# A change to a kernel

A Trainium2 kernel in raw Bass. Each change is traced through the code before it is run; then its result is given, and at the end why.

## The inputs

From the reference program:

~~~python
D_MODEL = 1024
BATCH = 1
SEQ = 1024
DEPTH = 2
N_META = 16
N_MIXERS = 2
N_ATTN_LAYERS = (DEPTH + N_MIXERS - 1) // N_MIXERS
N_REC_LAYERS = DEPTH // N_MIXERS
HEAD_DIM = 128
N_Q_HEADS = D_MODEL // HEAD_DIM
N_KV_HEADS = 2
GROUP = N_Q_HEADS // N_KV_HEADS
ATTN_IN = (N_Q_HEADS + 2 * N_KV_HEADS) * HEAD_DIM
WINDOW = 128
ATTN_BLOCK = 128
ROPE_THETA = 10000.0
REC_HEAD_DIM = 128
N_REC_HEADS = D_MODEL // REC_HEAD_DIM
REC_IN = 5 * D_MODEL
REC_CHUNK = 64
D_FF = 4 * D_MODEL
EPS = 1e-6
kernel_name = "hybrid_swa_hgrn2_meta_encoder"
_drawn_inputs = setup_inputs
def setup_inputs(seed: int = 0) -> dict:
    key = jax.random.key(seed)
    ks = jax.random.split(key, 16)
    nrm = lambda k, shape, scale: jax.random.normal(k, shape, jnp.float32) * scale
    return {
        "x": nrm(ks[0], (BATCH, SEQ, D_MODEL), 1.0),
        "meta_tokens": nrm(ks[1], (N_META, D_MODEL), 1.0),
        "mix_norm_w": 1.0 + nrm(ks[2], (DEPTH, D_MODEL), 0.02),
        "mlp_norm_w": 1.0 + nrm(ks[3], (DEPTH, D_MODEL), 0.02),
        "attn_w_in": nrm(ks[4], (N_ATTN_LAYERS, D_MODEL, ATTN_IN), D_MODEL ** -0.5),
        "attn_w_out": nrm(ks[5], (N_ATTN_LAYERS, N_Q_HEADS * HEAD_DIM, D_MODEL), (N_Q_HEADS * HEAD_DIM) ** -0.5),
        "attn_q_norm_w": 1.0 + nrm(ks[6], (N_ATTN_LAYERS, HEAD_DIM), 0.02),
        "attn_k_norm_w": 1.0 + nrm(ks[7], (N_ATTN_LAYERS, HEAD_DIM), 0.02),
        "attn_sink": nrm(ks[8], (N_ATTN_LAYERS, N_Q_HEADS), 0.5),
        "rec_w_in": nrm(ks[9], (N_REC_LAYERS, D_MODEL, REC_IN), D_MODEL ** -0.5),
        "rec_w_out": nrm(ks[10], (N_REC_LAYERS, D_MODEL, D_MODEL), D_MODEL ** -0.5),
        "rec_lb_fwd": nrm(ks[11], (DEPTH, D_MODEL), 0.5),
        "rec_lb_bwd": nrm(ks[12], (DEPTH, D_MODEL), 0.5),
        "rec_out_norm_w": 1.0 + nrm(ks[13], (N_REC_LAYERS, REC_HEAD_DIM), 0.02),
        "mlp_w_up": nrm(ks[14], (DEPTH, D_MODEL, D_FF), D_MODEL ** -0.5),
        "mlp_w_down": nrm(ks[15], (DEPTH, D_FF, D_MODEL), D_FF ** -0.5),
    }
def setup_inputs(seed=0):
    import zlib
    import numpy as np
    out = dict(_drawn_inputs(seed))
    spreads = {}
    factors = {'mix_norm_w': 4.807,
     'attn_q_norm_w': 8.0,
     'attn_k_norm_w': 8.0,
     'attn_sink': 8.0,
     'rec_lb_fwd': 5.987,
     'rec_lb_bwd': 5.963,
     'rec_out_norm_w': 20.901,
     'mlp_norm_w': 7.107}
    for name, (base, spread) in spreads.items():
        noise = np.random.default_rng([zlib.crc32(name.encode()), seed]).standard_normal(out[name].shape)
        drawn = base * np.exp(spread * noise) if base else spread * noise
        out[name] = __import__('jax').numpy.asarray(drawn.astype(out[name].dtype))
    for name, factor in factors.items():
        out[name] = (out[name] * factor).astype(out[name].dtype)
    return out
~~~

## The kernel

This version passes the check below. Parts that the changes do not touch are left out, as marked.

~~~python
from contextlib import ExitStack
import numpy as np
import concourse.bass as bass
from concourse import mybir
F32 = mybir.dt.float32
F32R = mybir.dt.float32r
U8 = mybir.dt.uint8
ALU = mybir.AluOpType
ACT = mybir.ActivationFunctionType
AX = mybir.AxisListType
P = 128
D = 1024
SEQ = 1024
META = 16
L = SEQ + META
KT = D // P
HEADS = 8
KV = 2
GROUP = HEADS // KV
FF = 4 * D
FF_GROUPS = FF // D
BLOCKS = SEQ // P
EPS = 1e-6
MASKED = -1e30
# ... lines 25 to 31 stand in the diff
OUT_TILES = KT
T_QKV = 0
T_ATT_OUT = T_QKV + QKV_TILES
T_MLP0 = T_ATT_OUT + OUT_TILES
MLP_TILES = FF_GROUPS * 2 * KT
T_REC = T_MLP0 + MLP_TILES
REC_TILES = HEADS * 5
T_REC_OUT = T_REC + REC_TILES
T_MLP1 = T_REC_OUT + OUT_TILES
T_END = T_MLP1 + MLP_TILES
C_QKV = 0
C_ATT_OUT = C_QKV + 3 * QKV_TILES
C_MLP0 = C_ATT_OUT + 3 * OUT_TILES
C_REC = C_MLP0 + 3 * MLP_TILES
HEAD_CHUNKS = 12
C_REC_OUT = C_REC + HEADS * HEAD_CHUNKS
C_MLP1 = C_REC_OUT + 2 * OUT_TILES
REC_V, REC_Q, REC_G, REC_FF, REC_FB = range(5)
REC_PARTS = [(1, ALL_CHUNKS), (0, REAL_CHUNKS), (4, REAL_CHUNKS), (2, ALL_CHUNKS), (3, REAL_CHUNKS)]
# ... lines 51 to 71 left out
def build_trunk(nc, x, meta_tokens, mix_norm_w, mlp_norm_w, attn_w_in, attn_w_out, attn_q_norm_w,
# ... lines 73 to 75 left out
    with ctx:
# ... lines 77 to 94 left out
        ones = at("ones", [P, P], F32, region(P * W4))
# ... lines 96 to 105 left out
        sink = small("sink", [P, HEADS])
        neg_sink = small("neg_sink", [P, HEADS])
        eps = small("eps", [P, 1])
        q_inv = small("q_inv", [P, BLOCKS + 1, HEADS])
        out_gain = small("out_gain", [P, 1])
        lb_tab = small("lb_tab", [P, 2, 2, HEADS])
        lb_max = small("lb_max", [P, 2, HEADS])
        lb = small("lb", [P, 2, HEADS])
        lb_rest = small("lb_rest", [P, 2, HEADS])
# ... lines 115 to 126 left out
        qT = at("qT", [P, HEADS, L], F32, reg_b)
# ... lines 128 to 146 left out
        o_rec = at("o_rec", [P, HEADS, SEQ], F32, reg_a)
        rec_space = {"a": [reg_a + HEADS * SEQ * W4, reg_a + 16 * ROW], "c": [reg_c + ROW, reg_c + 4 * ROW]}
# ... lines 149 to 157 left out
        queries = rec("a", "queries", [P, 2, SEQ])
        r_v = rec("a", "r_v", [P, L])
        r_q = rec("a", "r_q", [P, SEQ])
        r_vtok = rec("a", "r_vtok", [P, BLOCKS, P])
        k_tok = rec("a", "k_tok", [P, BLOCKS, P])
        meta_key = rec("a", "meta_key", [P, META])
        meta_gate = rec("a", "meta_gate", [P, META])
        gates = rec("c", "gates", [P, L + SEQ])
# ... lines 166 to 168 left out
        states = at("states", [P, 2, BLOCKS, P], F32, reg_a + HEADS * SEQ * W4)
        o_square = k_tok
        sig = at("sig", [P, 512], F32, scratch_at)
        out_tm = at("out_tm", [P, 2, BLOCKS, P], F32, reg_a)
        acc = ctx.enter_context(nc.psum_tensor("acc", [P, 2, 512], F32))
        work = ctx.enter_context(nc.psum_tensor("work", [P, 6, 512], F32))
        def sem(name):
            return ctx.enter_context(nc.semaphore(name))
# ... lines 177 to 210 left out
        masked = sem("masked")
        max_ready = sem("max_ready")
        exp_done = sem("exp_done")
        p_turned = sem("p_turned")
        p_copied = sem("p_copied")
        pv_done = sem("pv_done")
        o_scaled = sem("o_scaled")
        o_turned = sem("o_turned")
        o_hi_ready = sem("o_hi_ready")
        o_ready = sem("o_ready")
        hid_sq = sem("hid_sq")
        hid_hi_ready = sem("hid_hi_ready")
        hid_lo_ready = sem("hid_lo_ready")
        lb_ready = sem("lb_ready")
        lb_exp = sem("lb_exp")
        rec_raw = sem("rec_raw")
        rec_sig = sem("rec_sig")
        rec_part = sem("rec_part")
# ... lines 229 to 234 stand in the diff
        out_stored = [sem("out_stored0"), sem("out_stored1")]
        dve_step = sem("dve_step")
        act_step = sem("act_step")
        def hold(eng, s, value):
            if isinstance(value, int) and value <= 0:
                return
            eng.wait_ge(s, value)
            if not isinstance(value, int):
                eng.sem_inc(held, 1)
        class Steps:
            def __init__(self, eng, s):
                self.eng, self.s, self.n, self.used = eng, s, 0, 0
            def __call__(self, ins):
                ins.then_inc(self.s, 1)
                self.n = self.n + 1
                self.used += 1
                hold(self.eng, self.s, self.n)
            def loop(self, i, per):
# ... lines 253 to 258 left out
        def w_tile(w, row0, col):
            return w[row0:row0 + D, :][:, bass.ds(col, P)].rearrange("(k p) n -> p k n", p=P) \
                if isinstance(row0, int) else w[bass.ds(row0, D), :][:, bass.ds(col, P)].rearrange("(k p) n -> p k n", p=P)
        def tile_bank(e, j):
            return (e + j) % 2 if isinstance(e, int) else j % 2
        class QueryBlock:
            def __init__(self, unit, tiles_before, index, queries, col, key_col, keys, v_block, tiles, mask_col):
                self.unit = unit
                self.tiles_before = tiles_before
                self.index, self.queries, self.col = index, queries, col
# ... lines 269 to 278 left out
        def attention_steps(eng, do, step=None, per=0):
            def two(before, b, following):
                do((before, 1) if before else None, (b, 0), (b, 1), (following, 0) if following else None)
                do((b, 0), (b, 1), (following, 0) if following else None, (following, 1) if following else None)
            do(None, None, (META_QUERIES, 0), (META_QUERIES, 1))
            two(None, META_QUERIES, FIRST_BLOCK)
            two(META_QUERIES, FIRST_BLOCK, inner_block(1))
            with eng.Fori(1, BLOCKS - 2) as n:
                if step:
                    step.loop(n - 1, per)
                two(inner_block(n - 1), inner_block(n), inner_block(n + 1))
            if step:
                step.end(BLOCKS - 3, per)
            two(inner_block(BLOCKS - 3), inner_block(BLOCKS - 2), LAST_BLOCK)
            two(inner_block(BLOCKS - 2), LAST_BLOCK, None)
            do((LAST_BLOCK, 1), None, None, None)
        V_TURNED, DIAG_DONE, PAIR_DONE = 0, 1, 2
        KF_TURNED, SF_DONE, KB_TURNED, SB_DONE, OUT_DONE, SQ_SUMMED = 9, 10, 11, 12, 13, 14
        PE_EVENTS = 15
# ... lines 298 to 304 stand in the diff
        gate_f, gate_b = gates[:, META:META + SEQ], gates[:, L:L + SEQ]
        def on_pe(eng, head, event):
            hold(eng, r_pe, head * PE_EVENTS + event + 1)
        def on_act(eng, head, event):
            hold(eng, r_act, head * ACT_EVENTS + event + 1)
        def on_dve(eng, head, event):
            hold(eng, r_dve, head * DVE_EVENTS + event + 1)
# ... lines 312 to 334 stand in the diff
                        m = tr(blocks_of(0, b), r_v[:, META + b * P:META + (b + 1) * P], ident[:])
# ... lines 336 to 341 stand in the diff
                        mm(blocks_of(4, b), keys[:, 0, b * P:(b + 1) * P], qs, start=True, stop=False)
                        m = mm(blocks_of(4, b), keys[:, 1, b * P:(b + 1) * P], qs, start=False, stop=True)
                    m.then_inc(r_pe, 1)
                if 1 <= k <= LEVELS:
                    lv = k - 1
                    if lv > 0:
                        on_dve(pe, head, WIDENED + lv - 1)
                    if lv == 1:
                        on_act(pe, head, META_STATE)
                    for side, key_row in ((0, 1), (1, 0)):
                        for b in range(BLOCKS):
                            m = mm(work[:, 2 * (lv % 2) + side, b * (P // 2):(b + 1) * (P // 2)],
                                   keys[:, key_row, b * P:(b + 1) * P],
                                   half(queries[:, side], side, 1 << lv)[:, b], start=True, stop=True)
                    m.then_inc(r_pe, 1)
                if k == 8:
                    on_dve(pe, head, WIDENED + LEVELS - 1)
                    for b in range(BLOCKS - 1):
                        m = tr(blocks_of(2, b), keys[:, 0, b * P:(b + 1) * P], ident[:])
                    m.then_inc(r_pe, 1)
                if k == 9:
                    on_act(pe, head, KF_COPIED)
                    for b in range(BLOCKS - 1):
                        m = mm(blocks_of(4, b), k_tok[:, b], r_vtok[:, b], start=True, stop=True)
                    m.then_inc(r_pe, 1)
                    on_dve(pe, head, LEVELS_DONE)
                    for b in range(1, BLOCKS):
                        m = tr(blocks_of(0, b), keys[:, 1, b * P:(b + 1) * P], ident[:])
                    m.then_inc(r_pe, 1)
                if k == 10:
                    on_act(pe, head, KB_COPIED)
                    for b in range(1, BLOCKS):
                        m = mm(blocks_of(2, b), k_tok[:, b], r_vtok[:, b], start=True, stop=True)
                    m.then_inc(r_pe, 1)
                if k == 11:
                    on_dve(pe, head, SB_SCANNED)
                    for b in range(BLOCKS):
                        mm(blocks_of(4, b), r_vtok[:, b], pair_w[:, b], start=True, stop=False)
                        m = mm(blocks_of(4, b), states[:, 0, b], queries[:, 1, b * P:(b + 1) * P], start=False,
                               stop=b == BLOCKS - 1)
                        if b < BLOCKS - 1:
# ... lines 383 to 404 stand in the diff
            def widen(g_f, g_b, k_f, k_b, q_f, q_b, m, event):
                def sides(v):
                    return v.rearrange("p (n two m) -> p n two m", two=2, m=m)
                n = g_f.shape[1] // (2 * m)
                wide = [P, n, m]
                gf, gb = sides(g_f), sides(g_b)
                for v, side, g in ((k_f, 0, gf), (k_b, 1, gb), (q_f, 1, gf), (q_b, 0, gb)):
                    if v is not None:
                        s = sides(v)[:, :, side, :]
                        ins = tt(s, s, g[:, :, 1 - side, 0:1].to_broadcast(wide), ALU.mult)
                if event:
                    ins.then_inc(r_dve, 1)
                    on_dve(dve, *event)
                else:
                    step(ins)
                if k_b is not None:
                    tt(gb[:, :, 0, 0:1], gb[:, :, 0, 0:1], gb[:, :, 1, 0:1], ALU.mult)
                step(tt(gf[:, :, 0, 0:1], gf[:, :, 0, 0:1], gf[:, :, 1, 0:1], ALU.mult))
            def ops(head, k):
                if k == 0:
# ... lines 425 to 435 stand in the diff
                    on_pe(dve, head, DIAG_DONE)
                    on_act(dve, head, META_STATE)
                    nc.vector.tensor_copy(pair_w[:, 0:4].rearrange("p b t -> p (b t)"), work[:, 4])
                    step(nc.vector.tensor_copy(pair_w[:, 4:8].rearrange("p b t -> p (b t)"), work[:, 5]))
                    dve.sem_inc(r_dve, 1)
                if 1 <= k <= LEVELS:
                    lv = k - 1
                    on_pe(dve, head, PAIR_DONE + lv)
                    widen(gate_f, gate_b, keys[:, 0], keys[:, 1], queries[:, 1], queries[:, 0], 1 << lv,
                          (head, WIDENED + lv))
                    mw = 1 << lv
                    nodes = P // (2 * mw)
                    for side in range(2):
                        ins = nc.vector.copy_predicated(
                            half(pair_w[:].rearrange("p b t -> p (b t)"), side, mw),
                            level_mask[:, lv, side].rearrange("p (n m) -> p n m", m=mw).unsqueeze(1)
                            .to_broadcast([P, BLOCKS, nodes, mw]),
                            work[:, 2 * (lv % 2) + side].rearrange("p (b n m) -> p b n m", n=nodes, m=mw))
                    step(ins)
                if k == LEVELS:
                    nc.vector.tensor_copy(block_decay[:, 0], gate_f.rearrange("p (b t) -> p b t", t=P)[:, :, 0])
                    step(nc.vector.tensor_copy(block_decay[:, 1], gate_b.rearrange("p (b t) -> p b t", t=P)[:, :, 0]))
                    dve.sem_inc(r_dve, 1)
                if k == 9:
                    on_pe(dve, head, SF_DONE)
                    step(nc.vector.tensor_copy(states[:, 0, 0], meta_state[:]))
                    for b in range(BLOCKS - 1):
                        step(stt(states[:, 0, b + 1], states[:, 0, b], block_decay[:, 0, b:b + 1],
                                 work[:, 4 + b // 4, b % 4 * P:(b % 4 + 1) * P], ALU.mult, ALU.add))
                    dve.sem_inc(r_dve, 1)
                if k == 10:
                    on_pe(dve, head, SB_DONE)
                    step(nc.vector.tensor_copy(states[:, 1, BLOCKS - 2], work[:, 3, 3 * P:4 * P]))
                    for b in range(BLOCKS - 2, 0, -1):
# ... lines 470 to 483 stand in the diff
                z, scale = acc[:, k % 2, 0:wd], inv_rms[:, off:off + wd]
                o_view = o_rec[:, bass.ds(head, 1)].rearrange("p a t -> p (a t)")
                dst = {REC_V: r_v[:, off:off + wd], REC_Q: r_q[:, off - META:off - META + wd],
                       REC_G: o_view[:, off - META:off - META + wd] if part == REC_G else None,
                       REC_FF: gates[:, off:off + wd], REC_FB: gates[:, L - META + off:L - META + off + wd]}[part]
                tt(dst, z, scale, ALU.mult).then_inc(acc_free, 1)
                if part == REC_V:
                    return
                hold(dve, rec_sig, head * 9 + k - 2)
                if part in (REC_Q, REC_G):
                    step(tt(dst, dst, sig[:, 0:wd], ALU.mult))
# ... lines 495 to 509 stand in the diff
                tt(b_lo[:, n, META:], o_rec[:, n], b_hi[:, n, META:].bitcast(F32), ALU.subtract).then_inc(o_split, 1)
            step(tt(lb_max[:], lb_tab[:, :, 0], lb_tab[:, :, 1], ALU.max))
            for row in range(2):
                step(tt(lb_tab[:, :, row], lb_tab[:, :, row], lb_max[:], ALU.subtract))
            dve.sem_inc(lb_ready, 1)
            dve.wait_ge(lb_exp, 1)
            step(tt(lb_max[:], lb_tab[:, :, 0], lb_tab[:, :, 1], ALU.add))
            step(nc.vector.reciprocal(lb_max[:], lb_max[:]))
            step(tt(lb[:], lb_tab[:, :, 1], lb_max[:], ALU.mult))
            step(ts(lb_rest[:], lb[:], -1.0, 1.0, ALU.mult, ALU.add))
            head_loop(dve, slots, step, REC_STEPS)
        def act_recurrence(act):
            fn = nc.scalar.activation
            def ops(head, k):
                if k == 0:
                    on_pe(act, head, V_TURNED)
                    fn(meta_tok[0:META, 0:2].rearrange("p b t -> p (b t)"), work[0:META, 2, 0:2 * P], ACT.Copy)
                    fn(r_vtok[:].rearrange("p b t -> p (b t)"), work[:, 0:2].rearrange("p b t -> p (b t)"),
                       ACT.Copy).then_inc(r_act, 1)
                if k == 1:
                    on_pe(act, head, DIAG_DONE)
                    fn(meta_state[:], work[:, 3, 0:P], ACT.Copy).then_inc(r_act, 1)
                if k == 8:
                    on_pe(act, head, KF_TURNED)
                    fn(k_tok[:, 0:4].rearrange("p b t -> p (b t)"), work[:, 2], ACT.Copy)
                    fn(k_tok[:, 4:7].rearrange("p b t -> p (b t)"), work[:, 3, 0:3 * P], ACT.Copy).then_inc(r_act, 1)
                if k == 9:
                    on_pe(act, head, KB_TURNED)
                    fn(k_tok[:, 1:4].rearrange("p b t -> p (b t)"), work[:, 0, P:], ACT.Copy)
                    fn(k_tok[:, 4:8].rearrange("p b t -> p (b t)"), work[:, 1], ACT.Copy).then_inc(r_act, 1)
                if k == 11:
# ... lines 541 to 550 stand in the diff
                    return
                hold(act, acc_free, C_REC + head * HEAD_CHUNKS + k + 3)
                if part in (REC_Q, REC_G):
                    src = r_q[:, off - META:off - META + wd] if part == REC_Q else \
                        o_rec[:, bass.ds(head, 1), off - META:off - META + wd].rearrange("p a t -> p (a t)")
                    fn(sig[:, 0:wd], src, ACT.Sigmoid).then_inc(rec_sig, 1)
                else:
                    at0 = off if part == REC_FF else L - META + off
                    g = gates[:, at0:at0 + wd]
# ... lines 560 to 577 stand in the diff
               ACT.Exp).then_inc(lb_exp, 1)
            head_loop(act, slots)
        @block.sync
        def _(sp):
            for k in range(KT):
                sp.dma_start(x_tm[:, :, k * P:(k + 1) * P],
                             x[0, :, k * P:(k + 1) * P].rearrange("(b p) f -> p b f", p=P)).then_inc(x_loaded[k], 16)
            def load(t, slot, src):
                hold(sp, w_lo_ready, t + 1)
                sp.dma_start(w_raw[:, slot], src).then_inc(raw_loaded[slot], 16)
            def load_pairs(t0, w, row0, tiles):
                with sp.Fori(0, tiles // 2) as i:
                    for j in range(2):
                        load(t0 + i * 2 + j, j, w_tile(w, row0, i * (2 * P) + j * P))
            def load_mlp(t0, layer):
                with sp.Fori(0, FF_GROUPS) as g:
                    with sp.Fori(0, KT // 2) as i:
                        for j in range(2):
# ... lines 596 to 604 left out
            if LAYERS > 1:
                with sp.Fori(0, HEADS // 2) as i:
# ... lines 607 to 620 left out
        def _(pool):
            nc.gpsimd.memset(ones[:], 1.0).then_inc(ones_ready, 1)
            nc.gpsimd.memset(eps[:], EPS).then_inc(ones_ready, 1)
            pool.sem_inc(w_lo_ready, 2)
# ... lines 625 to 634 left out
        def _(pe):
            mm, tr = nc.tensor.matmul, nc.tensor.transpose
            def weights(t):
                hold(pe, w_lo_ready, t + 3)
            def product(c, bank, slot, hi, lo, off, n):
                hold(pe, acc_free, c + 1)
                for k in range(KT):
                    for w, a in ((w_hi, hi), (w_hi, lo), (w_lo, hi)):
                        m = mm(acc[:, bank, 0:n], w[:, slot, k], a[:, k, off:off + n],
                               start=(k == 0 and w is w_hi and a is hi), stop=(k == KT - 1 and w is w_lo))
# ... lines 645 to 653 left out
            def rms_sum(n, chunks):
                pe.wait_ge(x_ready, 1 + KT * (n + 1))
                for j, (off, width) in enumerate(chunks):
                    mm(work[:, j, 0:width], ones[:], sum_sq[:, off:off + width], start=True,
# ... lines 658 to 686 left out
            def q_squares(n):
                hold(pe, q_sq_ready, n + 1)
                hold(pe, q_sq_taken, n)
                for b in range(BLOCKS):
                    mm(work[:, 3, b:b + 1], square[:, META + b * P:META + (b + 1) * P], ones[:, 0:1],
                       start=True, stop=True)
                mm(work[0:META, 3, BLOCKS:BLOCKS + 1], square[:, 0:META], ones[:, 0:1],
                   start=True, stop=True).then_inc(q_sq_summed, 1)
            def k_squares(n):
                pe.wait_ge(q_sq_ready, n + 1)
                pe.wait_ge(q_sq_taken, n)
                for j, (off, width) in enumerate(ALL_CHUNKS):
                    m = mm(work[:, j, 0:width], ones[:], square[:, off:off + width], start=True, stop=True)
# ... lines 700 to 703 left out
            with pe.Fori(1, HEADS // 2) as i:
# ... lines 705 to 725 left out
            def scores(b, g):
                nq = b.queries
                hold(pe, q_staged, b.unit + g + 1)
                hold(pe, masked, b.unit + g)
                for hd in range(GROUP):
                    lhs = q_block[:, hd, 0:nq]
                    mm(work[0:nq, hd, 0:META], lhs, kT[:, g, 0:META], start=True, stop=True)
                    m = mm(work[0:nq, hd, META:b.width], lhs, kT[:, g, bass.ds(b.key_col, b.keys)],
                           start=True, stop=True)
                m.then_inc(scores_done, 1)
            def turn_output(b, g):
                nq = b.queries
# ... lines 738 to 742 left out
            def outputs(b, g):
                probs, nq = (probs0, probs1)[g], b.queries
# ... lines 745 to 756 left out
                for hd in range(GROUP):
                    for j in range(b.tiles):
                        n = META if j == 0 else P
                        v = v_meta[:, g * P:(g + 1) * P] if j == 0 else \
                            v_tok[:, bass.ds(b.v_block + (j - 1), 1), g * P:(g + 1) * P].rearrange("p b d -> p (b d)")
                        m = mm(acc[0:nq, 0, hd * P:(hd + 1) * P], p_keys[0:n, j, hd, 0:nq], v,
# ... lines 763 to 771 left out
            pe.sem_inc(p_copied, 2)
# ... lines 773 to 795 left out
        def _(dve):
            step = Steps(dve, dve_step)
            tt, ts, stt = nc.vector.tensor_tensor, nc.vector.tensor_scalar, nc.vector.scalar_tensor_tensor
            dve.sem_inc(acc_free, 2)
            dve.sem_inc(w_used, 2)
            def product_done(c, last):
                hold(dve, acc_done, c + 1)
                if last:
                    dve.sem_inc(w_used, 1)
            dve.sem_inc(x_ready, 1)
            def split_input(n, w, which, lo, hi, off, width):
                hold(dve, x_hi_ready, n + 1)
                stt(lo[:, bass.ds(which, 1), off:off + width], h[:, bass.ds(which, 1), off:off + width],
                    norm_w[:, w, bass.ds(which, 1)], hi[:, bass.ds(which, 1), off:off + width].bitcast(F32),
                    ALU.mult, ALU.subtract)
                hold(dve, square_ready, n + 1)
                tt(sum_sq[:, off:off + width], sum_sq[:, off:off + width], square[:, off:off + width],
                   ALU.add).then_inc(x_ready, 1)
                hold(dve, x_ready, n + 2)
            def rms_inverse(n, chunks):
                for j, (off, width) in enumerate(chunks):
                    dve.wait_ge(rms_root, n + j + 1)
                    step(nc.vector.reciprocal(inv_rms[:, off:off + width], inv_rms[:, off:off + width]))
            def add_to_h(which, c, bank, off, width, last):
                product_done(c, last)
                hs = h[:, bass.ds(which, 1), off:off + width].rearrange("p a n -> p (a n)")
                tt(hs, hs, acc[:, bank, 0:width], ALU.add).then_inc(acc_free, 1)
            def project_out(c0, n0, w, lo, hi, chunks, split):
# ... lines 824 to 827 left out
                with dve.Fori(0, KT // 2) as i:
                    for j in range(2):
# ... lines 830 to 832 left out
                        if split is not None:
                            dve.sem_inc(h_ready, 1)
                        if split:
                            split_input(n0 + i * 2 + j, w, i * 2 + j, lo, hi, off, width)
            def mlp(c0, n0, w, z_hi, z_lo, x_lo, x_hi, chunks, split):
# ... lines 838 to 840 left out
                def group(g):
                    with dve.Fori(0, KT // 2) as i:
                        for j in range(2):
                            for q, (off, wd) in enumerate(chunks):
# ... lines 845 to 847 left out
                                stt(hidden[:, s, 0:wd], acc[:, s, 0:wd], 0.0, inv_rms[:, off:off + wd], ALU.max,
                                    ALU.mult).then_inc(acc_free, 1)
                                hold(dve, hid_hi_ready, done + g * (KT * m) + n + 1)
                                zs = bass.ds(i * 2 + j, 1)
                                tt(z_lo[:, zs, off:off + wd].rearrange("p a n -> p (a n)"), hidden[:, s, 0:wd],
# ... lines 853 to 865 left out
            def head_out(c, s):
                for q, (off, wd) in enumerate(ALL_CHUNKS):
                    product_done(c + q, q == 2)
                    tt(raw[:, s, off:off + wd], acc[:, (s * 3 + q) % 2, 0:wd], inv_rms[:, off:off + wd],
                       ALU.mult).then_inc(acc_free, 1)
                hold(dve, acc_free, c + 5)
                dve.sem_inc(raw_ready, 1)
            def rotate(n, s, dst, which):
                hold(dve, swap_done, n * 32 + 32)
                step(stt(swapped[:, s], swapped[:, s], qk_gain[:, which, 1:2], sin, ALU.mult, ALU.mult))
                step(stt(dst, raw[:, s], qk_gain[:, which, 0:1], cos, ALU.mult, ALU.mult))
                step(tt(dst, dst, swapped[:, s], ALU.add))
                dve.sem_inc(rope_done, 1)
            def take_q_sum(n):
                hold(dve, q_sq_summed, n + 1)
                nc.vector.tensor_copy(q_inv[:, 0:BLOCKS, bass.ds(n, 1)],
                                      work[:, 3, 0:BLOCKS].rearrange("p (b a) -> p b a", a=1))
                step(nc.vector.tensor_copy(q_inv[0:META, BLOCKS, bass.ds(n, 1)], work[0:META, 3, BLOCKS:BLOCKS + 1]))
                dve.sem_inc(q_sq_taken, 1)
            def norm_k(n):
                dve.wait_ge(k_root, n - 7)
                step(nc.vector.reciprocal(square[:], square[:]))
                step(tt(kT[:, n - 8], kT[:, n - 8], square[:], ALU.mult))
                dve.sem_inc(q_sq_taken, 1)
            step(nc.vector.memset(q_inv[:], 1.0))
            dve.wait_ge(rope_loaded, 16)
            qh = lambda n: qT[:, bass.ds(n, 1)].rearrange("p a n -> p (a n)")
# ... lines 893 to 897 left out
            with dve.Fori(1, HEADS // 2) as i:
# ... lines 899 to 903 left out
            step.end(HEADS // 2 - 1, 8)
# ... lines 905 to 910 left out
            for g in range(KV):
                for q, (off, wd) in enumerate(ALL_CHUNKS):
                    product_done(30 + 3 * g + q, q == 2)
                    tt(vT[:, g, off:off + wd], acc[:, (3 * g + q) % 2, 0:wd], inv_rms[:, off:off + wd],
                       ALU.mult).then_inc(acc_free, 1)
                if g == 0:
                    norm_k(9)
            dve.sem_inc(q_inv_ready, 1)
            dve.wait_ge(q_inv_ready, 2)
            step(nc.vector.reciprocal(q_inv[:], q_inv[:]))
            step(ts(q_inv[:], q_inv[:], float(P) ** -0.5, None, ALU.mult))
            dve.sem_inc(q_inv_ready, 1)
            dve.wait_ge(band_loaded, 16)
            def soft_max(b, g):
                probs, nq, w = (probs0, probs1)[g], b.queries, b.width
                hold(dve, scores_done, b.unit + g + 1)
                hold(dve, pv_done, b.unit + (g - 1))
                for hd in range(GROUP):
                    ins = nc.vector.tensor_tensor_reduce(
                        probs[0:nq, hd, 0:w], work[0:nq, hd, 0:w], band_mask[0:nq, b.mask_col:b.mask_col + w],
                        1.0, LOWEST, ALU.add, ALU.max, row_max[0:nq, hd:hd + 1])
                step(ins)
                dve.sem_inc(masked, 1)
                qi = q_inv[0:nq, bass.ds(b.index, 1), g * GROUP:(g + 1) * GROUP].rearrange("p a h -> p (a h)")
                heads = slice(g * GROUP, (g + 1) * GROUP)
                step(stt(row_max[0:nq], row_max[0:nq], -1.0, qi, ALU.mult, ALU.mult))
                step(tt(neg_max[0:nq, g], row_max[0:nq], neg_sink[0:nq, heads], ALU.min))
                step(tt(sink_exp[0:nq, g], neg_max[0:nq, g], sink[0:nq, heads], ALU.add))
                dve.sem_inc(max_ready, 1)
            def split_output(b, g):
                nq = b.queries
                hold(dve, o_hi_ready, b.unit + g + 1)
                cols = bass.ds(b.col, nq)
                step(tt(a_lo[:, g * GROUP:(g + 1) * GROUP, cols],
                        acc[:, 1, :].rearrange("p (h d) -> p h d", h=GROUP)[:, :, 0:nq],
                        a_hi[:, g * GROUP:(g + 1) * GROUP, cols].bitcast(F32), ALU.subtract))
                dve.sem_inc(o_ready, 1)
            def scale_output(b, g):
                nq = b.queries
                hold(dve, exp_done, b.unit + g + 1)
                step(tt(den[0:nq, g], den[0:nq, g], sink_exp[0:nq, g], ALU.add))
                step(nc.vector.reciprocal(rden[0:nq], den[0:nq, g]))
                hold(dve, pv_done, b.unit + g + 1)
                hold(dve, o_turned, b.unit + g)
                step(tt(o_tok[0:nq], acc[0:nq, 0, :].rearrange("p (h d) -> p h d", h=GROUP),
                        rden[0:nq].unsqueeze(2).to_broadcast([nq, GROUP, P]), ALU.mult))
                dve.sem_inc(o_scaled, 1)
# ... lines 958 to 964 left out
            step(ts(neg_sink[:], sink[:], -1.0, None, ALU.mult))
# ... lines 966 to 982 left out
        def _(act):
            fn = nc.scalar.activation
# ... lines 985 to 995 left out
            act.dma_start(out_gain[:], col(rec_out_norm_w[0])).then_inc(small_loaded, 16)
# ... lines 997 to 1000 left out
            def split_input(n, w, which, hi, off, width):
                ds = bass.ds(which, 1)
                fn(hi[:, ds, off:off + width], h[:, ds, off:off + width], ACT.Identity,
                   scale=norm_w[:, w, ds]).then_inc(x_hi_ready, 1)
                hold(act, x_ready, n + 1)
                fn(square[:, off:off + width].rearrange("p (a n) -> p a n", a=1), h[:, ds, off:off + width],
                   ACT.Square).then_inc(square_ready, 1)
            def rms_roots(n, chunks):
                for j, (off, width) in enumerate(chunks):
                    act.wait_ge(rms_summed, n + j + 1)
                    fn(inv_rms[:, off:off + width], work[:, j, 0:width], ACT.Sqrt, bias=eps[:],
                       scale=1.0 / D).then_inc(rms_root, 1)
# ... lines 1013 to 1017 left out
            def mlp(c0, z_hi, chunks):
# ... lines 1019 to 1021 left out
                with act.Fori(0, FF_GROUPS) as g:
                    with act.Fori(0, KT // 2) as i:
                        for j in range(2):
                            for q, (off, wd) in enumerate(chunks):
# ... lines 1026 to 1028 left out
                                fn(hidden[:, s, 0:wd], hidden[:, s, 0:wd], ACT.Square).then_inc(hid_sq, 1)
                                hold(act, hid_sq, n + 1)
                                fn(z_hi[:, bass.ds(i * 2 + j, 1), off:off + wd].rearrange("p a n -> p (a n)"),
# ... lines 1032 to 1034 left out
            for k in range(KT):
                act.wait_ge(turned, k + 1)
                b0 = 3 * (k % 2)
                fn(h[:, k, 0:META], work[:, b0 + 2, 0:META], ACT.Copy)
                fn(h[:, k, META:META + 512], work[:, b0, :], ACT.Copy)
                fn(h[:, k, META + 512:], work[:, b0 + 1, :], ACT.Copy).then_inc(h_ready, 1)
# ... lines 1041 to 1045 left out
            def head(n, s):
# ... lines 1047 to 1050 left out
                fn(square[:], raw[:, s], ACT.Square).then_inc(q_sq_ready, 1)
            def k_norm_root(n):
                act.wait_ge(q_sq_summed, n + 1)
                for j, (off, wd) in enumerate(ALL_CHUNKS):
                    r = fn(square[:, off:off + wd], work[:, j, 0:wd], ACT.Sqrt, bias=eps[:], scale=1.0 / P)
# ... lines 1056 to 1058 left out
            with act.Fori(1, HEADS // 2) as i:
# ... lines 1060 to 1067 left out
            fn(square[:], raw[:, 1], ACT.Square).then_inc(q_sq_ready, 1)
            k_norm_root(9)
            act.wait_ge(q_inv_ready, 1)
            fn(q_inv[:], q_inv[:], ACT.Sqrt, bias=eps[:], scale=1.0 / P).then_inc(q_inv_ready, 1)
# ... lines 1072 to 1075 left out
            for g in range(KV):
                for b in range(0, BLOCKS, 4):
                    fn(v_tok[:, b:b + 4, g * P:(g + 1) * P],
                       work[:, 2 * g + b // 4, :].rearrange("p (b d) -> p b d", b=4), ACT.Copy).then_inc(v_copied, 1)
            fn(v_meta[:], work[0:META, 4, 0:KV * P], ACT.Copy).then_inc(v_copied, 1)
            act.wait_ge(q_inv_ready, 3)
            def stage_q(b, g):
                hold(act, scores_done, b.unit + g)
                fn(q_block[:, :, 0:b.queries], qT[:, g * GROUP:(g + 1) * GROUP, bass.ds(b.col, b.queries)],
                   ACT.Copy).then_inc(q_staged, 1)
            def exps(b, g):
                probs, nq, w = (probs0, probs1)[g], b.queries, b.width
                hold(act, max_ready, b.unit + g + 1)
                for hd in range(GROUP):
                    head = g * GROUP + hd
                    fn(probs[0:nq, hd, 0:w], probs[0:nq, hd, 0:w], ACT.Exp, bias=neg_max[0:nq, g, hd:hd + 1],
                       scale=q_inv[0:nq, bass.ds(b.index, 1), head:head + 1].rearrange("p a h -> p (a h)"),
                       accum_out=den[0:nq, g, hd:hd + 1])
                fn(sink_exp[0:nq, g], sink_exp[0:nq, g], ACT.Exp).then_inc(exp_done, 1)
            def copy_p(b, g):
                e, nq = b.tiles_before + g * b.tiles, b.queries
                for j in range(b.tiles):
                    hold(act, p_turned, e + (j - 1))
                    n = META if j == 0 else P
                    fn(p_keys[0:n, j, :, 0:nq],
                       work[0:n, 4 + tile_bank(e, j), :].rearrange("p (h q) -> p h q", h=GROUP)[:, :, 0:nq],
                       ACT.Copy).then_inc(p_copied, 1)
            def split_o(b, g):
                hold(act, o_turned, b.unit + g + 1)
                fn(a_hi[:, g * GROUP:(g + 1) * GROUP, bass.ds(b.col, b.queries)],
                   acc[:, 1, :].rearrange("p (h d) -> p h d", h=GROUP)[:, :, 0:b.queries],
# ... lines 1107 to 1128 left out
            for n in range(KT):
# ... lines 1130 to 1132 left out
                fn(out_tm[:, n % 2, 4:8].rearrange("p b f -> p (b f)"), work[:, 2 * (n % 2) + 1],
# ... lines 1134 to 1150 left out
~~~

## The check

Each version is built for the chip and then run in the instruction-level simulator with its race detector on. The run must end, and the outputs must be finite and agree with the reference within bounds. A version can fail by a data race, a semaphore race, a deadlock, NaN or inf, wrong values, a read of memory that it has not written, or a refusal by the build. The simulator fills memory that was never written with NaN and refuses most reads of bytes that still belong to an earlier tile.

## Change 1, to the kernel above

~~~diff
--- before.py
+++ after.py
@@ -25,7 +25,7 @@
 LOWEST = -3e38
 LEVELS = 7
 LAYERS = 2
-REC_STEPS = 2 * 52
+REC_STEPS = 2 * 59
 ALL_CHUNKS = [(0, 352), (352, 344), (696, 344)]
 REAL_CHUNKS = [(META, 512), (META + 512, 512)]
 QKV_TILES = HEADS + 2 * KV
@@ -229,6 +229,7 @@
         r_pe = sem("r_pe")
         r_act = sem("r_act")
         r_dve = sem("r_dve")
+        head_done = sem("head_done")
         o_hi_split = sem("o_hi_split")
         o_split = sem("o_split")
         out_copied = [sem("out_copied_dve"), sem("out_copied_act")]
@@ -298,7 +299,7 @@
         V_COPIED, META_STATE, KF_COPIED, KB_COPIED, OUT_SQUARED, OUT_ROOT = range(6)
         ACT_EVENTS = 6
         STARTED, DIAG_COPIED, WIDENED = 0, 1, 2
-        LEVELS_DONE, SF_SCANNED, SB_SCANNED, HEAD_DONE = 9, 10, 11, 12
+        LEVELS_DONE, SF_SCANNED, SB_SCANNED, GATED = 9, 10, 11, 12
         DVE_EVENTS = 13
         PART_CHUNKS = [(part, q, off, wd, q == len(chunks) - 1)
                        for part, (_, chunks) in enumerate(REC_PARTS) for q, (off, wd) in enumerate(chunks)]
@@ -312,23 +313,22 @@
         def half(row, side, m):
             return row.rearrange("p (b n two m) -> p b n two m", two=2, m=m, n=P // (2 * m))[:, :, :, side, :]
         def head_loop(eng, slots, step=None, per=0):
-            slots(None, 0, 0)
+            slots(None, None, 0, 0)
+            slots(None, 0, 1, 1)
             with eng.Fori(0, HEADS // 2 - 1) as i:
                 if step:
                     step.loop(i, per)
                 for j in range(2):
-                    slots(i * 2 + j, i * 2 + (j + 1), (j + 1) % 2)
+                    slots(i * 2 + j, i * 2 + (j + 1), i * 2 + (j + 2), j)
             if step:
                 step.end(HEADS // 2 - 1, per)
-            slots(HEADS - 2, HEADS - 1, 1)
-            slots(HEADS - 1, None, 0)
+            slots(HEADS - 2, HEADS - 1, None, 0)
         def pe_recurrence(pe, product, weights):
             mm, tr = nc.tensor.matmul, nc.tensor.transpose
             def blocks_of(bank, b, width=P):
                 return work[:, bank + b // 4, b % 4 * P:b % 4 * P + width]
             def piece(head, k):
                 if k == 0:
-                    on_dve(pe, head, STARTED)
                     tr(work[0:META, 2, 0:P], meta_key[:], ident[:])
                     tr(work[0:META, 2, P:2 * P], r_v[:, 0:META], ident[:])
                     for b in range(BLOCKS):
@@ -336,6 +336,7 @@
                     m.then_inc(r_pe, 1)
                 if k == 1:
                     on_act(pe, head, V_COPIED)
+                    on_dve(pe, head, STARTED)
                     mm(work[:, 3, 0:P], meta_tok[0:META, 0], meta_tok[0:META, 1], start=True, stop=True)
                     for b in range(BLOCKS):
                         qs = r_q[:, b * P:(b + 1) * P]
@@ -383,22 +384,27 @@
                             m = mm(blocks_of(4, b), states[:, 1, b], queries[:, 0, b * P:(b + 1) * P], start=False,
                                    stop=True)
                     m.then_inc(r_pe, 1)
-                if k == 12:
-                    on_act(pe, head, OUT_SQUARED)
-                    for j in range(2):
-                        m = mm(work[:, j], ones[:], o_square[:, 4 * j:4 * j + 4].rearrange("p b t -> p (b t)"),
-                               start=True, stop=True)
-                    m.then_inc(r_pe, 1)
-            def slots(head, proj, parity):
-                for k in range(13):
-                    if head is not None:
-                        piece(head, k)
-                    if proj is not None and k < HEAD_CHUNKS:
+            def sum_squares(head):
+                on_act(pe, head, OUT_SQUARED)
+                on_dve(pe, head, GATED)
+                for j in range(2):
+                    m = mm(work[:, 4 + j], ones[:], o_square[:, 4 * j:4 * j + 4].rearrange("p b t -> p (b t)"),
+                           start=True, stop=True)
+                m.then_inc(r_pe, 1)
+            def slots(finished, head, proj, parity):
+                for k in range(HEAD_CHUNKS):
+                    if proj is not None:
                         part, q, off, wd, last = PART_CHUNKS[k]
                         slot = (5 * parity + part) % 2
                         if q == 0:
                             weights(T_REC + proj * 5 + part)
                         product(C_REC + proj * HEAD_CHUNKS + k, k % 2, slot, b_hi, b_lo, off, wd)
+                    if k == 0 and finished is not None:
+                        sum_squares(finished)
+                    if head is not None:
+                        piece(head, k)
+                if proj is None:
+                    sum_squares(head)
             head_loop(pe, slots)
         def dve_recurrence(dve, step, product_done):
             tt, ts, stt = nc.vector.tensor_tensor, nc.vector.tensor_scalar, nc.vector.scalar_tensor_tensor
@@ -425,11 +431,7 @@
                     ts(keys[:, 0], gate_f, -1.0, 1.0, ALU.mult, ALU.add)
                     ts(keys[:, 1], gate_b, -1.0, 1.0, ALU.mult, ALU.add)
                     tt(queries[:, 1], r_q[:], gate_f, ALU.mult)
-                    tt(queries[:, 0], r_q[:], gate_b, ALU.mult)
-                    ts(meta_key[:], gates[:, 0:META], -1.0, 1.0, ALU.mult, ALU.add)
-                    step(nc.vector.tensor_copy(meta_gate[:], gates[:, 0:META]))
-                    for lv in range(4):
-                        widen(meta_gate[:], meta_gate[:], meta_key[:], None, None, None, 1 << lv, None)
+                    step(tt(queries[:, 0], r_q[:], gate_b, ALU.mult))
                     dve.sem_inc(r_dve, 1)
                     on_pe(dve, head, V_TURNED)
                 if k == 1:
@@ -470,14 +472,25 @@
                         step(stt(states[:, 1, b - 1], states[:, 1, b], block_decay[:, 1, b:b + 1],
                                  work[:, 2 + b // 4, b % 4 * P:(b % 4 + 1) * P], ALU.mult, ALU.add))
                     dve.sem_inc(r_dve, 1)
-                if k == 12:
-                    on_act(dve, head, OUT_ROOT)
-                    inv = k_tok[:].rearrange("p b t -> p (b t)")
-                    step(nc.vector.reciprocal(inv, inv))
-                    step(tt(inv, inv, work[:, 4:6].rearrange("p b t -> p (b t)"), ALU.mult))
+                if k == HEAD_CHUNKS - 1:
+                    on_pe(dve, head, OUT_DONE)
                     gated = o_rec[:, bass.ds(head, 1)].rearrange("p a t -> p (a t)")
-                    step(stt(gated, inv, out_gain[:], gated, ALU.mult, ALU.mult))
+                    step(stt(gated, work[:, 4:6].rearrange("p b t -> p (b t)"), out_gain[:], gated, ALU.mult, ALU.mult))
                     dve.sem_inc(r_dve, 1)
+            def normalize(head, quarter):
+                on_act(dve, head, OUT_ROOT)
+                cols = slice(quarter * 256, (quarter + 1) * 256)
+                inv = k_tok[:].rearrange("p b t -> p (b t)")[:, cols]
+                step(nc.vector.reciprocal(inv, inv))
+                gated = o_rec[:, bass.ds(head, 1), cols].rearrange("p a t -> p (a t)")
+                step(tt(gated, gated, inv, ALU.mult))
+                if quarter == 3:
+                    dve.sem_inc(head_done, 1)
+            def meta_keys():
+                ts(meta_key[:], gates[:, 0:META], -1.0, 1.0, ALU.mult, ALU.add)
+                step(nc.vector.tensor_copy(meta_gate[:], gates[:, 0:META]))
+                for lv in range(4):
+                    widen(meta_gate[:], meta_gate[:], meta_key[:], None, None, None, 1 << lv, None)
             def leave(head, k):
                 part, q, off, wd, last = PART_CHUNKS[k]
                 product_done(C_REC + head * HEAD_CHUNKS + k, last)
@@ -495,15 +508,23 @@
                 else:
                     i = part - REC_FF
                     step(ts(dst, dst, lb_rest[:, i, bass.ds(head, 1)], lb[:, i, bass.ds(head, 1)], ALU.mult, ALU.add))
-            def slots(head, proj, parity):
-                for k in range(13):
+            def slots(finished, head, proj, parity):
+                for k in range(HEAD_CHUNKS):
+                    if proj is not None and k == HEAD_CHUNKS - 1:
+                        leave(proj, k)
                     if head is not None:
                         ops(head, k)
-                    if proj is not None and k < HEAD_CHUNKS:
+                    if proj is not None and k < HEAD_CHUNKS - 1:
                         leave(proj, k)
-                    if proj is None and k < HEADS - 1:
-                        split_head(k)
+                    if proj is not None and k == 9:
+                        meta_keys()
+                    if finished is not None and k < 4:
+                        normalize(finished, k)
+                    if proj is None and 4 <= k < 4 + HEADS - 1:
+                        split_head(k - 4)
                 if proj is None:
+                    for quarter in range(4):
+                        normalize(head, quarter)
                     split_head(HEADS - 1)
             def split_head(n):
                 dve.wait_ge(o_hi_split, n + 1)
@@ -541,10 +562,10 @@
                     on_pe(act, head, OUT_DONE)
                     fn(o_square[:].rearrange("p b t -> p (b t)"), work[:, 4:6].rearrange("p b t -> p (b t)"),
                        ACT.Square).then_inc(r_act, 1)
-                if k == 12:
-                    on_pe(act, head, SQ_SUMMED)
-                    fn(o_square[:].rearrange("p b t -> p (b t)"), work[:, 0:2].rearrange("p b t -> p (b t)"),
-                       ACT.Sqrt, bias=eps[:], scale=1.0 / P).then_inc(r_act, 1)
+            def root(head):
+                on_pe(act, head, SQ_SUMMED)
+                fn(o_square[:].rearrange("p b t -> p (b t)"), work[:, 4:6].rearrange("p b t -> p (b t)"),
+                   ACT.Sqrt, bias=eps[:], scale=1.0 / P).then_inc(r_act, 1)
             def leave(head, k):
                 part, q, off, wd, last = PART_CHUNKS[k]
                 if part == REC_V:
@@ -560,18 +581,22 @@
                     fn(g, g, ACT.Sigmoid).then_inc(rec_sig, 1)
             def split_head(n):
                 act.wait_ge(acc_free, C_REC_OUT + 2)
-                if n == HEADS - 1:
-                    on_dve(act, HEADS - 1, HEAD_DONE)
+                act.wait_ge(head_done, n + 1)
                 fn(b_hi[:, n, META:], o_rec[:, n], ACT.Copy).then_inc(o_hi_split, 1)
-            def slots(head, proj, parity):
-                for k in range(13):
+            def slots(finished, head, proj, parity):
+                for k in range(HEAD_CHUNKS):
+                    if k == 0 and finished is not None:
+                        root(finished)
+                    if proj is not None and k == HEAD_CHUNKS - 1:
+                        leave(proj, k)
                     if head is not None:
                         ops(head, k)
-                    if proj is not None and k < HEAD_CHUNKS:
+                    if proj is not None and k < HEAD_CHUNKS - 1:
                         leave(proj, k)
-                    if proj is None and k < HEADS - 1:
-                        split_head(k)
+                    if proj is None and 4 <= k < 4 + HEADS - 1:
+                        split_head(k - 4)
                 if proj is None:
+                    root(head)
                     split_head(HEADS - 1)
             act.wait_ge(lb_ready, 1)
             fn(lb_tab[:].rearrange("p a b c -> p (a b c)"), lb_tab[:].rearrange("p a b c -> p (a b c)"),
~~~

### Trace

1. The hunks, in order.
- REC_STEPS goes from 104 to 118.
- A semaphore `head_done` is added.
- DVE event 12 is renamed GATED; DVE_EVENTS stays 13.
- `head_loop` becomes a three-stage pipeline: finished, head, proj.
- PE `piece` 0 loses the STARTED wait, and piece 1 gains it.
- PE's k=12 block becomes `sum_squares`, into work banks 4 and 5. The product now precedes the piece.
- DVE k=0 loses the meta work, which becomes `meta_keys` at k=9 of the projected head.
- DVE k=12 becomes a gating op at k=11 plus four `normalize` quarters (o_rec, k_tok). Leave 11 precedes ops 11.
- ACT k=12 becomes `root`, reading banks 4 and 5. `split_head` waits on `head_done` and moves to k=4..10.

2. Step count per slot. The old sum is k0 9, diag 1, levels 7*2=14, decay 1, SF scan 8, SB scan 7, tail 3, leaves 4+5=9, which gives 52 and agrees with the constant. The new sum is k0 1, `meta_keys` 1+8=9, diag 1, levels 14, decay 1, 8, 7, gating 1, quarters 4*2=8, leaves 9, which gives 59. Two slots per trip give 118, which is the constant.

3. Head coverage. The prologue projects 0, then runs (None,0,1). Trips i=0..2 with j=0,1 give (0,1,2), (1,2,3), up to (5,6,7). The tail is (6,7,None). Parity for proj 2,3,... is j=0,1, so it matches proj mod 2, and the weight slot `(5 * parity + part) % 2` alternates as the tiles do. Each head is projected, run and finished once.

4. Event numbering.
- PE: `sum_squares(finished)` increments as SQ_SUMMED (14) before `piece(head, 0)` increments V_TURNED of the next head.
- ACT: `root(finished)` is event 5, before V_COPIED of the next head.
- DVE: STARTED, DIAG, seven WIDENED, LEVELS_DONE, SF, SB, GATED make 13. `normalize` touches only `head_done`.
The numbering holds, the tail included.

5. Does PE read meta_key or r_v too early, now that STARTED is not awaited in piece 0? In slot (0,1,2), PE first runs product chunk c = C_REC+24, with `hold(pe, acc_free, c + 1)`. acc_free starts at 2, so c-1 leaves are done, meaning indices up to C_REC+22, which is chunk 10 of head 1. DVE runs leave 9, then `meta_keys` with its last op waited by step, then leave 10 with its increment. r_v was written by leaves 0 to 2. Both are ordered. In slot (6,7,None) there is no product, but `sum_squares(6)` waits `on_dve(pe, head, GATED)`, which follows leave 11 of head 7. In slot (None,0,1) the product of head 1 supplies the wait. This closes.

6. Does `meta_keys` read finished gates, and does it overwrite a meta_key in use? PART_CHUNKS is V 0-2, Q 3-4, G 5-6, FF 7-9, FB 10-11. Columns 0:16 of gates come from chunk 7, whose last `ts` is stepped. The current head's meta_key was read in piece 0, and DVE waited on V_TURNED at k=0. meta_gate belongs to DVE alone. The current head's widening and block_decay reads of gates end in ops 7, before leave 7 writes them. This closes.

7. Overwrites at DVE k=0 and k=1. keys, queries and pair_w were last read by PE in pieces 9 and 11; DVE waited on OUT_DONE at k=11, so removing the OUT_ROOT wait leaves them ordered. r_q is read by piece 1 and rewritten at leave 3, after PAIR_DONE+2 was awaited.

8. work banks.
- `sum_squares` writes 4 and 5. Both readers of the output are awaited: ACT by OUT_SQUARED, DVE by GATED.
- Piece 1 writes 4 and 5 again. It waits on V_COPIED, which ACT issues after `root`, the reader of 4 and 5. ACT is strict FIFO, and V_COPIED is a later ACT completion.
- Piece 0 writes 0, 1 and 2. KB_COPIED and SB_SCANNED were awaited by pieces 10 and 11.
No write overlaps an unordered read.

9. Reads of banks 4 and 5 at k=11. ACT has `on_pe(act, head, OUT_DONE)` and then Square over `work[:, 4:6]`. DVE has `on_pe(dve, head, OUT_DONE)` and then `stt(gated, work[:, 4:6]...)`. Does anything order the two? No: before the change DVE waited on OUT_ROOT, so it came after ACT. Now both can stream the same banks and partitions together. The Trainium skill's PSUM page says that two engines on one bank and quadrant raise PSUM_COLLISION, reads against reads included. On silicon that is a real hazard. Neither access writes those bytes, so an ordinary conflict rule over bytes finds nothing, and computed values do not change. Whether the detector counts two reads of a bank as a bank conflict is not settled by the printed lines. This stays open.

10. k_tok. ACT squares into it after OUT_DONE, which follows PE's last k_tok read in piece 10. `root` rewrites it after SQ_SUMMED. `normalize` at k=0..3 waits on OUT_ROOT and takes columns 0:256 through 768:1024, disjoint. ACT's next write is at k=8 after KF_TURNED; piece 8 waits on WIDENED+6, issued by DVE at k=7, past all four quarters. This closes.

11. o_rec. Gating reads the gate written by leaves 5 and 6 in the previous slot and multiplies by output and gain. The quarters then multiply by the reciprocal root. The product is the old one reordered, and the squares still come from the raw output. proj writes another head's row. Each quarter's last tt is stepped, and `head_done` rises once, at quarter 3.

12. Operand legality. The stt has one PSUM input of 1024 fp32, an SBUF scalar out_gain and an SBUF tensor, all starting at partition 0. The VectorE page permits one PSUM tensor input. Quarter views are [P,256] on both sides. The `sum_squares` outputs are 512 fp32, one bank each.

13. Deadlock, slot (0,1,2). PE product 0 needs leave 10 of head 1, already past. `sum_squares(0)` needs ACT's square and DVE's gating from the previous slot. ACT `root(0)` needs only that. DVE ops 0 signals STARTED before waiting on V_TURNED. Product 2 needs leave 0, which follows V_TURNED. At k=11, PE runs product 11 (needs leave 9) and then piece 11 (needs SB_SCANNED). DVE leave 11 needs product 11 and ACT's sigmoid; ACT leave 11 needs DVE's tt, issued before DVE waits on rec_sig. No cycle appears.

14. Tail. ACT `split_head(0..6)` at k=4..10 waits for head_done 1..7; the 7th comes from DVE at k=3. acc_free reaches C_REC_OUT+2 after the last leave, in the slot before, so b_hi has no product readers left. DVE's `split_head(k - 4)` waits for ACT's at the same k, and ACT's ops 8 and 9 need only earlier DVE events. At the end GATED(7), `sum_squares(7)`, `root(7)`, `normalize(7)`, head_done 8, ACT split 7 and DVE split 7 form a chain without a cycle.

15. Weighing. Counts, events, buffers and waits agree. The riskiest moved read is meta_key in piece 0, closed by `hold(pe, acc_free, c + 1)` and, in the tail, by the GATED wait. The one remaining exposure is the unordered pair of reads on work banks 4 and 5 at k=11. It would be a bank conflict if the detector reports reads against reads, but it involves no write and changes no value. The forecast is a pass, with that exposure as the main doubt.

Verdict before the run: it passes the check (chance of passing: 66 in 100).

### Result

The version failed with a data race.

~~~text
PsumBankConflict: PSUM bank conflict (core 0): Activation READ(work) and the earlier DVE READ(work) both use PSUM bank 6, partitions 0-31, and nothing orders them: the earlier instruction is DVE instruction #882 and engine Activation is only synchronized with DVE instructions through #880.
Prior Instruction I-7075 : DVE TensorScalarPtr wait:S[r_pe]>=14 out=[dt.float32@o_rec_98_set:[[8192, 128], [1, 1024]]] in=[dt.float32@work_set+2048:[[3072, 128], [1, 1024]], dt.float32@out_gain_62_set:[[1, 128], [1, 1]], dt.float32@o_rec_98_set:[[8192, 128], [1, 1024]]] op0=AluOpType.mult reverse0=False op1=AluOpType.mult reverse1=False apply_transpose=False is_tensor_scalar_addr=False is_scalar_tensor_tensor=True is_tensor_tensor_scan=False negate_second_output=False  update:S[dve_step]++1
Current Instruction I-9749 : ACT Activation wait:S[r_pe]>=14 out=[dt.float32@k_tok_104_set:[[1024, 128], [1, 1024]]] in=[dt.float32@work_set+2048:[[3072, 128], [1, 1024]], 0, 1, 0] func=ActivationFunctionType.Square  update:S[r_act]++1
~~~

## Trying a fix

Step 9 found this fault: I-7075 is the gating `stt`, I-9749 ACT's Square, both waiting only for `r_pe` 14. `work` bank 4 is PSUM bank 6, after the two banks of `acc`. DVE must wait for OUT_SQUARED before gating; the gate's early place stays.

~~~diff
--- before.py
+++ after.py
@@ -475,4 +475,5 @@
                 if k == HEAD_CHUNKS - 1:
                     on_pe(dve, head, OUT_DONE)
+                    on_act(dve, head, OUT_SQUARED)
                     gated = o_rec[:, bass.ds(head, 1)].rearrange("p a t -> p (a t)")
                     step(stt(gated, work[:, 4:6].rearrange("p b t -> p (b t)"), out_gain[:], gated, ALU.mult, ALU.mult))
~~~

OUT_SQUARED comes with the Square's completion, so both banks are free of ACT when gating starts. ACT reaches the Square without GATED, and its leave 11 needs only DVE's earlier `tt`, so no cycle forms. The next `r_act` increment, OUT_ROOT, follows SQ_SUMMED and hence GATED. No step is added, so 118 stands. The recurrence's other bank handovers pass through PE waits. A second fault in the reordered buffers, hidden by this one, is the main risk. Chance of passing: 86 in 100.

The patched version passed the check.

The pass confirms that ordering the Square before the gating `stt` removes the conflict, and it showed no second fault; the patched version was not run on a chip. The patch cures the fault and keeps the early gate. It gives up the overlap of those two reads. The kept `on_pe(dve, head, OUT_DONE)` adds no order, since OUT_SQUARED already follows OUT_DONE.

## Why change 1 failed

The rule is that two engines on one PSUM bank and quadrant need an order, reads against reads included; the Trainium skill's PSUM page states it. Before the change the DVE waited on OUT_ROOT, and ACT's root comes after ACT's Square, so the DVE read was ordered.

A chip would be harmed if the reads overlap: the same page reports ScalarE-read with VectorE-read raising `PSUM_COLLISION`, with mostly wrong data in colliding readers. This kernel on a chip: not run.

The trace in hindsight. Step 9 found the very pair, quoted both waits and cited the PSUM page, then left open whether the detector counts two reads. Against the fault it weighed that "Neither access writes those bytes, so an ordinary conflict rule over bytes finds nothing, and computed values do not change." The checker does not work on bytes alone: it reports two reads of a bank. The page that the step cites states that reads collide and that colliding readers mostly get wrong data, so "computed values do not change" does not hold for silicon. Step 15 repeated "changes no value" and forecast a pass.

Step 8 checked only writes against reads on the banks; it should have asked for bank order between any two engines. Step 7 treated the removed OUT_ROOT wait as covered by OUT_DONE, which holds for the SBUF buffers it names but not for ACT's read of the banks. Step 12 names the wrong page: the limit of one PSUM tensor input is stated on the PSUM page, and the `stt` keeps to it. The count of 59 steps in step 2 stands, and the patched version leaves it as it is.

To carry over. When a change replaces a wait on ACT by a wait on PE before a DVE read of PSUM, look for an ACT read of the same bank released by the same PE event: two reads on one bank and quadrant need an order too.
